# A change to a kernel

A Trainium2 kernel in raw Bass. Each change is traced through the code before it is run; then its result is given, and at the end why.

## The inputs

From the reference program:

~~~python
D_MODEL = 1024
BATCH = 1
SEQ = 256
DEPTH = 2
N_MEM = 256
N_MIXERS = 2
D_MIX = D_MODEL
XA_HEADS = 4
XA_HEAD_DIM = D_MODEL // 16
D_XA = XA_HEADS * XA_HEAD_DIM
D_TOK = D_MIX - D_XA
CONV_WIDTH = 3
ML_HEADS = 4
ML_HEAD_DIM = D_TOK // ML_HEADS
ML_CHUNK = 64
QK_CONV_WIDTH = 4
D_FF = 256 * int(math.ceil(8 * D_MODEL / 3 / 256))
LN_EPS = 1e-5
DEEPNORM_ALPHA = (2.0 * DEPTH) ** 0.25
DEEPNORM_BETA = (8.0 * DEPTH) ** -0.25
N_CONV_LAYERS = (DEPTH + 1) // 2
N_MLSTM_LAYERS = DEPTH // 2
D_IN_CONV = 3 * D_TOK + D_XA
D_IN_MLSTM = 4 * D_TOK + 2 * ML_HEADS + D_XA
DEPTH_2 = 1
CHUNK = 64
MAX_STREAM_CHUNKS = 64
POOL_WINDOWS = (2, 4, 8, 16)
POOL_GROUPS = len(POOL_WINDOWS)
D_POOL = D_MODEL // 2
POOL_GW = D_POOL // POOL_GROUPS
D_CONV = D_MODEL // 2
CONV_WIDTH_2 = 31
N_HEADS = 8
QK_NOPE = 64
QK_ROPE = 32
V_HEAD = 64
Q_LORA = 384
KV_LORA = 256
ROPE_THETA = 10000.0
Q_BLOCK = 128
N_BRANCH = 3
OFF_CONV = D_POOL
OFF_Q = OFF_CONV + 2 * D_CONV
N_EXPERTS = 16
def setup_inputs(seed=0):
    out = dict(first_inputs(seed))
    for name, value in second_inputs(seed + 1).items():
        if name != "x":
            out[name + "_2"] = value
    return out
def setup_inputs(seed=0):
    import zlib
    import numpy as np
    out = dict(_drawn_inputs(seed))
    spreads = {}
    factors = {'head_norm_g': 4.162,
     'b_gate_2': 2.727,
     'conv_b_2': 3.393,
     'conv_ln_g_2': 3.398,
     'conv_ln_b_2': 8.0,
     'q_norm_g_2': 8.0,
     'kv_norm_g_2': 4.369,
     'ln2_b_2': 2.796,
     'pool_scale_2': 5.841}
    for name, (base, spread) in spreads.items():
        noise = np.random.default_rng([zlib.crc32(name.encode()), seed]).standard_normal(out[name].shape)
        drawn = base * np.exp(spread * noise) if base else spread * noise
        out[name] = jnp.asarray(drawn.astype(out[name].dtype))
    for name, factor in factors.items():
        out[name] = (out[name] * factor).astype(out[name].dtype)
    return out
~~~

## The kernel

This version passes the check below. Parts that the changes do not touch are left out, as marked.

~~~python
import collections
import math
from contextlib import ExitStack
import numpy as np
import concourse.bass as bass
from concourse import mybir
from concourse.alu_op_type import AluOpType as ALU
D = 1024
T = 256
FF = 2816
NEXP = 16
NG = 4
# ... lines 13 to 20 left out
def weight_tiles():
    tiles = []
    def ffn(gate, up, down, gi, ui, di, chunks, up0, late=None):
# ... lines 24 to 33 left out
    def rows(name, idx, blocks, n0, n1, step=2):
        for k in range(0, blocks, step):
            tiles.append((name, idx, k, k + step, n0, n1))
# ... lines 37 to 54 left out
    tiles.append(("w_in_mlstm", (0,), 0, 8, 3072, 3080))
    tiles.append(("w_in_mlstm", (0,), 0, 8, 3080, 3336))
    rows("w_in_mlstm", (0,), 8, 1536, 2304)
    for j in range(3):
        for part in range(2):
            n = 768 * part + 256 * j
            tiles.append(("w_in_mlstm", (0,), 0, 8, n, n + 256))
    rows("w_in_mlstm", (0,), 8, 2304, 3072)
# ... lines 63 to 70 stand in the diff
            tiles.append(("w_in_2", (0,), 0, 8, n, n + 256))
    tiles.append(("w_uq_2", (0,), 0, 3, 0, 512))
    tiles.append(("w_uq_2", (0,), 0, 3, 512, 768))
    tiles.append(("w_ukv_2", (0,), 0, 2, 0, D))
    def gates(b):
        for j in range(4):
            n = 2208 + 1024 * b + 256 * j
            tiles.append(("w_in_2", (0,), 0, 8, n, n + 256))
# ... lines 79 to 91 left out
    for e in range(NEXP + 1):
        if e < NEXP:
            rows("exp_w_up_2", (0, e), 8, 0, D)
        if e:
            for n in range(2):
                tiles.append(("exp_w_down_2", (0, e - 1), 0, 4, 512 * n, 512 * n + 512))
    return tiles
def tile_width(t):
# ... lines 100 to 106 stand in the diff
    POFF[_n] = (_o, _o + _w)
    _o += _w
NPAR = _o
# ... lines 110 to 112 left out
AR = 10500
class Signal:
    def __init__(self, sem, step=1):
        self.sem, self.step, self.value, self.after, self.dry = sem, step, 0, {}, True
    def up(self, *events):
        self.value += self.step
        for event in events:
            self.after[event] = self.value
        return self.sem, self.step
    def at(self, *event):
        return self.sem, self.after.get(event, self.step) if self.dry else self.after[event]
    def now(self):
        return self.sem, max(self.value, self.step)
    def mark(self, *event):
        self.after[event] = self.value
    def knows(self, *event):
        return event in self.after
Pass = collections.namedtuple("Pass", "pe act dve whi_made wlo_made")
class Need:
    def __init__(self, e):
        self.e, self.met = e, {}
    def wait_ge(self, sem, value):
        if self.met.get(id(sem), 0) < value:
            self.e.wait_ge(sem, value)
            self.met[id(sem)] = value
# ... lines 138 to 144 left out
class Stream:
# ... lines 146 to 151 left out
    def tile(self, look=LOOK):
        self.upto(self.taken + look)
        self.taken += 1
    def ahead(self, look=LOOK):
        self.upto(self.taken + look - 1)
    def rows(self, ntile, hook={}, tail=False, opened=False):
        for group in row_groups(ntile, tail, opened):
            if not (opened and group[0] == 0):
                for i in range(len(group)):
                    self.tile(LOOK - i)
            for j in group:
                if j in hook:
                    hook[j]()
# ... lines 165 to 171 left out
def blocks(ap, n):
    return ap.rearrange("p (b n) -> p b n", n=n)
def flat3(z):
    return z.rearrange("p b n -> p (b n)")
# ... lines 176 to 179 left out
    def __init__(self, ar, at=0):
        self.ar, self.at = ar, at
    def take(self, n):
        self.at += n
        assert self.at <= AR, self.at
        return self.ar[:, self.at - n:self.at]
def program(nc, A, out):
# ... lines 187 to 190 left out
    with ctx:
        def sb(name, shape, dt=f32):
            return ctx.enter_context(nc.sbuf_tensor(name, shape, dt))
        def sem(name):
            return ctx.enter_context(nc.semaphore(name))
# ... lines 196 to 201 left out
        xhi, xlo = xs[:, 0, :, :], xs[:, 1, :, :]
        mhi = sb("mhi", [128, 8, T], f32r)
        mlo = sb("mlo", [128, 8, T], f32r)
# ... lines 205 to 208 left out
        par = sb("par", [128, NPAR])
# ... lines 210 to 219 left out
        cs = sb("cs", [128, 2, 2, 16])
        gsel = sb("gsel", [128, 2, T], f32r)
        tsel = sb("tsel", [128, 2, T], f32r)
        ar = sb("ar", [128, AR])
        bank_t = [ctx.enter_context(nc.psum_tensor(f"psw{i}", [128, 512], f32)) for i in range(4)]
        bank_t += [ctx.enter_context(nc.psum_tensor(f"psy{i}", [128, 512], f32)) for i in range(4)]
        def P(name, a=0, b=None):
            lo, hi = POFF[name]
            return par[:, lo + a:(hi if b is None else lo + b)]
        ident = P("ident")
        gbv = gb[:, :, :].rearrange("p a d -> p (a d)")
        pe, act, dve, pool = [Signal(sem(n)) for n in ("s_pe", "s_act", "s_dve", "s_pool")]
        whi_made, wlo_made = Signal(sem("s_whi")), Signal(sem("s_wlo"))
        pe2, act2, dve2 = [Signal(sem(n)) for n in ("o_pe", "o_act", "o_dve")]
        whi_made2, wlo_made2 = Signal(sem("o_whi")), Signal(sem("o_wlo"))
        main = Pass(pe, act, dve, whi_made, wlo_made)
        over = Pass(pe2, act2, dve2, whi_made2, wlo_made2)
        raw_in = [Signal(sem(f"s_raw{i}"), 16) for i in range(NR + 2)]
# ... lines 238 to 245 stand in the diff
            offs.append(offs[-1] + 128 * tile_width(t))
        main_tiles = len(tiles)
        expert0 = next(i for i, t in enumerate(tiles) if t[0] == "exp_w_up_2")
        offs = offs[:-1] + offs[expert0:-1]
        tiles = tiles + tiles[expert0:]
        more0 = next(i for i, t in enumerate(tiles) if t[0] == "w_router_2") + 5
# ... lines 252 to 255 left out
        place = {}
# ... lines 257 to 267 left out
        cosA = cs[:, 0, :, :]
        sinA = cs[:, 1, :, :]
# ... lines 270 to 276 left out
        arena = Arena(ar)
# ... lines 278 to 283 left out
        arena = Arena(ar)
# ... lines 285 to 305 left out
        gin = ar[:, 0:2 * D]
        arena = Arena(ar)
        va_s = ar[:, 0:1024].rearrange("p (t h n) -> p t h n", t=2, h=8)
        cq = arena.take(2 * 384).rearrange("p (t n) -> p t n", t=2)
        ck = arena.take(2 * 288).rearrange("p (t n) -> p t n", t=2)
        ss = arena.take(8)
        hfl = hf[:, :, :, :].rearrange("p a b n -> p (a b n)")
# ... lines 313 to 323 stand in the diff
        dwt = P("conv_dw").rearrange("p (b w) -> p b w", w=31)
        more = arena.take(2 * T)
# ... lines 326 to 331 stand in the diff
        G2 = [gb[:, s, 512 * h:512 * h + 512] for s in range(2) for h in range(2)]
        gate_t = (G0, G1, G2)
# ... lines 334 to 340 stand in the diff
        sq = zc[:, :, 0:256]
        pTr = kT[:, 0, :, :]
        pp = blocks(ar[:, 0:2 * D], D)
        arena = Arena(ar, 2 * D)
        pbc = arena.take(NG * T).rearrange("p (e n) -> p e n", e=NG)
        sel4 = arena.take(NG * 128)[0:NG].rearrange("p (e n) -> p e n", e=NG)
        earlier = arena.take(128)
# ... lines 348 to 390 left out
        def tensor(e):
# ... lines 392 to 394 left out
            def mm(o, l, rr, start, stop):
                return e.matmul(o, l, rr, start=start, stop=stop)
            def tr(o, i, n):
                return e.transpose(o, i, ident[0:n, 0:n])
            class Tile:
                def __init__(self, name, n0=None, made=wlo_made):
                    self.i = i = st["tile"]
                    t = tiles[i]
                    assert t[0] == name and (n0 is None or t[4] == n0), (t, name, n0)
                    st["tile"] += 1
                    self.kb, self.k0, self.n, self.made, self.cuts = t[3] - t[2], t[2], t[5] - t[4], made, part_cuts(t)
                    self.hi, self.lo = tile_views(i)
                def wait(self, k):
                    need.wait_ge(*self.made.at(self.i, sum(k >= c for c in self.cuts[1:])))
                def used(self):
                    return ("tile", self.i)
# ... lines 411 to 416 left out
            def bank(*key):
                st["bank"] += 1
                return claim((st["bank"] - 1) % 4, *key)
            def x_rows(n, t=None):
                def wait(k):
                    for t_ in range(2) if t is None else [t]:
                        need.wait_ge(*dve.at("xT", n, k // 4, t_))
                return wait
# ... lines 425 to 433 left out
            def pair(key, w, hi, lo, wait, m=128):
                b = bank(*key)
                for j in range(w.n // m):
                    ins = cols(b[0:m, 256 * j:256 * j + 256], w, m * j, m, hi, lo, wait)
                ins.then_inc(*pe.up(("bank", key), w.used()))
# ... lines 439 to 451 left out
            def rows_of(w, t, hi, lo, k0, mine, start, stop, wait, done=()):
                for i, outs in enumerate([[o] for o in mine] if stop else [mine]):
                    for k in range(w.kb):
                        w.wait(k)
                        wait(k0 + k)
                        lh, ll = hi[:, k0 + k, 128 * t:128 * t + 128], lo[:, k0 + k, 128 * t:128 * t + 128]
                        st_, en = start and k == 0, stop and k == w.kb - 1
                        for o, c0, c1 in outs:
                            mm(o, lh, w.hi[:, k, c0:c1], st_, False)
                        for o, c0, c1 in outs:
                            mm(o, lh, w.lo[:, k, c0:c1], False, False)
                        for o, c0, c1 in outs:
                            ins = mm(o, ll, w.hi[:, k, c0:c1], False, en)
                    if i < len(done):
                        ins.then_inc(*pe.up(*done[i]))
            def big_rows(tag, name, ntile, hi, lo, wait, splits=((0, 512), (512, 1024)), n0=None, hook={}, tail=False, opened=None):
# ... lines 468 to 470 left out
                for group in row_groups(ntile, tail, opened):
                    begun = opened and group[0] == 0
                    ws = opened["w"] if begun else [Tile(name, n0) for _ in group]
                    for t in range(1 if begun else 0, 2):
                        for j, w in zip(group, ws):
                            stop = j == ntile - 1
                            done = [[("y", tag, t, i)] for i in range(2)] if stop else [[]]
# ... lines 478 to 484 left out
            def open_half(f, ws, t, wait):
                b = bank("open", f, t)
                for i, w in enumerate(ws):
                    done = ([("bank", ("open", f, t))] if i else []) + ([w.used()] if t else [])
# ... lines 489 to 497 left out
            def ffn(f, n, opened=None):
# ... lines 499 to 521 left out
                ws = [Tile("ffn_w_down"), Tile("ffn_w_down")]
# ... lines 523 to 585 left out
            def mlstm_mixer():
# ... lines 587 to 604 left out
                def attend(h):
                    rows = [(192 * h, 192 * h + 128), (192 * h + 128, 192 * h + 192)] if h % 2 == 0 else [
# ... lines 607 to 673 left out
            open_half(3, opened, 0, x_rows(5, 0))
# ... lines 675 to 678 left out
            latents = {"w": [Tile("w_in_2"), Tile("w_in_2")], "y": [claim(4 + j, "y", "latent", j) for j in range(2)]}
            for j, w in enumerate(latents["w"]):
                rows_of(w, 0, xhi, xlo, w.k0, [(latents["y"][i][:, 0:c1 - c0], c0, c1) for i, (c0, c1) in enumerate(latent)], j == 0, False,
# ... lines 682 to 689 stand in the diff
                    need.wait_ge(*dve.at("lat", 1, i))
# ... lines 691 to 699 stand in the diff
                for t in range(2):
                    rows_of(w, t, mhi[:, 4:7, :], mlo[:, 4:7, :], 0, [(y[2 * t + i][:, 0:wdt], 0, wdt)], True, True,
                            lambda k: need.wait_ge(*dve.at("latT", 1, 1)), [[("uq", i), w.used()]] if t else ())
            y = [bank("y", "ukv", j) for j in range(4)]
            w = Tile("w_ukv_2")
            for t in range(2):
                rows_of(w, t, hhi[:, 0, :, :], hlo[:, 0, :, :], 0, [(y[2 * t + i][:, :], 512 * i, 512 * i + 512) for i in range(2)], True, True,
                        lambda k: need.wait_ge(*dve.at("latT", 1, 1)), [[("y", "ukv", t, 0)], [("y", "ukv", t, 1)] + ([w.used()] if t else [])])
            gate = {"n": 0}
            def gate_half():
                n, j, f = gate["n"] // 8, gate["n"] // 2 % 4, gate["n"] % 2
                gate["n"] += 1
                if f == 0:
                    gate["w"] = Tile("w_in_2", 2208 + 1024 * n + 256 * j)
                w, b = gate["w"], bank("gate", n, j, f)
                ins = cols(b[:, 0:256], w, 128 * f, 128, xhi, xlo, x_rows(6))
                ins.then_inc(*pe.up(("bank", ("gate", n, j, f)), *([w.used()] if f else [])))
            def project(name, hi, lo, wait, banks):
                for j in range(2):
                    w = Tile(name, 512 * j)
                    for f in range(4):
# ... lines 721 to 742 stand in the diff
                ins.then_inc(*pe.up(("bank", ("qkT", h))))
            def scores(h):
# ... lines 745 to 750 left out
            def turn_p(h):
# ... lines 752 to 755 left out
                ins.then_inc(*pe.up(("bank", ("pT", h))))
            def values(h):
# ... lines 758 to 762 left out
                need.wait_ge(*act.at("pT", h))
# ... lines 764 to 798 left out
            project("mla_proj_2", mhi[:, 0:4, :], mlo[:, 0:4, :], lambda k: need.wait_ge(*dve.at("headsT", 1)),
                    [claim(4 + j, "y", "mla", j) for j in range(4)])
            project("conv_proj_2", mhi[:, 4:8, :], mlo[:, 4:8, :], lambda k: need.wait_ge(*dve.at("convT")),
# ... lines 802 to 947 left out
        def scalar(e):
            need = Need(e)
            def took(key):
                return ("empty", key)
            def copy(o, i, **k):
                return e.activation(o, i, ACT.Copy, **k)
# ... lines 954 to 963 left out
            def from_bank(key, o, i, *events, **k):
                need.wait_ge(*pe.at("bank", key))
                copy(o, i(place[key]), **k).then_inc(*act.up(took(key), *events))
            def flat(b):
# ... lines 968 to 1058 left out
            def mlstm_mixer():
# ... lines 1060 to 1068 left out
                def weights(h):
# ... lines 1070 to 1073 left out
                    e.activation(wt[:, h, 256:384], b[:, 128:256], ACT.Exp, bias=ac[:, 1, h:h + 1],
                                 scale=-1.0).then_inc(*act.up(("decay", h), took(("decay", h))))
# ... lines 1076 to 1092 left out
                def states(h):
                    b = place["states", h]
                    need.wait_ge(*dve.at("den", h))
                    for t in range(2):
                        copy(hb[:, t, h, :], b[:, 256 * t:256 * t + 192],
                             scale=den[:, 1, h, t:t + 1]).then_inc(*act.up(("hb", h, t), *([took(("states", h))] if t else [])))
# ... lines 1099 to 1128 left out
            def rotary():
# ... lines 1130 to 1132 left out
                e.activation(cosA, cw[:, 3, :, :], ACT.Sin).then_inc(*act.up(("cs",)))
            need.wait_ge(*xT_in.at("xT"))
            copy(xhi[:, 0:4, :], xTr[:, 0:4, :]).then_inc(*act.up(("xhi", 0, 0, 0), ("xhi", 0, 0, 1)))
            w.upto(0)
            need.wait_ge(*xT2_in.at("xT"))
            copy(xhi[:, 4:8, :], xTr[:, 4:8, :]).then_inc(*act.up(("xhi", 0, 1, 0), ("xhi", 0, 1, 1)))
# ... lines 1139 to 1176 left out
            w.rows(4, opened=True)
            for t in range(2):
                need.wait_ge(*pe.at("y", "latent", t, 1))
                for i, wdt in ((0, 384), (1, 256)):
                    if t or i:
# ... lines 1182 to 1190 stand in the diff
                    copy(mhi[:, 4 + k, :] if i == 0 else hhi[:, 0, k, :], place["latentT", i, k][:, 0:256],
                         scale=P(g, k, k + 1)).then_inc(*act.up(("lathi", i, k)))
            for j in range(2):
                w.tile()
                w.tile()
                need.wait_ge(*pe.at("bank", ("glu", 1, j)))
# ... lines 1197 to 1202 stand in the diff
                for t in range(2):
                    o = qf[:, t, :, :].rearrange("p h n -> p (h n)")[:, 512 * i:512 * i + wdt]
                    copy(o, place["y", "uq", 2 * t + i][:, 0:wdt]).then_inc(*act.up(("qf", i, t), took(("y", "uq", 2 * t + i))))
            w.rows(1)
            for t in range(2):
                need.wait_ge(*pe.at("y", "ukv", t, 1))
                for i in range(2):
# ... lines 1210 to 1215 stand in the diff
                gate["n"] += 1
                if f == 0:
                    w.tile()
                blk = 8 * n + 2 * j + f
                need.wait_ge(*pe.at("bank", ("gate", n, j, f)))
                e.activation(gate_t[n][j][:, 256 * f:256 * f + 256], place["gate", n, j, f][:, 0:256], ACT.Identity if n else ACT.Sigmoid,
                             bias=P("b_gate", blk, blk + 1)).then_inc(*act.up(("gate", n, j), took(("gate", n, j, f))))
            def gate_sigmoid(n, j):
# ... lines 1224 to 1242 stand in the diff
                for t, (c0, c1) in enumerate(halves):
                    ins = e.activation(S[h % 3][:, c0:c1], S[h % 3][:, c0:c1], ACT.Exp, bias=mx_s[:, 2 * h + t:2 * h + t + 1],
# ... lines 1245 to 1259 left out
            for q in range(2):
                need.wait_ge(*pe.at("bank", ("headsT", q)))
                copy(mhi[:, 2 * q:2 * q + 2, :], blocks(place["headsT", q][:, :], 256)).then_inc(*act.up(("headshi", q)))
            gate_half()
            need.wait_ge(*dve.at("normed"))
            for k in range(4):
                e.activation(ca[:, k, :], ca[:, k, :], ACT.Silu, bias=P("conv_lb", k, k + 1),
                             scale=P("conv_g", k, k + 1)).then_inc(*act.up(("ca", k)))
# ... lines 1268 to 1271 left out
            copy(mhi[:, 4:8, :], ca).then_inc(*act.up(("convhi",)))
# ... lines 1273 to 1276 left out
            for i in range(2):
                w.tile()
                for j in (2 * i, 2 * i + 1):
                    need.wait_ge(*dve.at("sum", j))
                    copy(mhi[:, 2 * j:2 * j + 2, :], mgb[:, 2 * j:2 * j + 2, :]).then_inc(*act.up(("mergedhi", j)))
            need.wait_ge(*p_in.at("pT"))
            copy(hhi[:, 0, :, :], pTr).then_inc(*act.up(("pThi",)))
# ... lines 1284 to 1295 left out
            for t in range(2):
                need.wait_ge(*dve.at("x", 7, t, 1))
                copy((mhi, mlo)[0][:, :, :].rearrange("p b n -> p (b n)")[:, D * t:D * t + D], x[:, t, :]).then_inc(*act.up(("tokhi", t)))
            need.wait_ge(*pool.at("sel4"))
            copy(s_of, sel4).then_inc(*act.up(("s_of",)))
# ... lines 1301 to 1318 left out
                def up(ex):
                    for _ in range(4):
                        w.tile()
                    need.wait_ge(*s.pe.at("up", ex))
                    if ex > 1:
                        need.wait_ge(*s.dve.at("hT", ex - 2))
                    e.activation(flat3(hf[:, ex % 2, :, :]), place["egate", v, ex][:, :],
                                 ACT.Silu).then_inc(*s.act.up(("silu", ex), took(("egate", v, ex))))
                    w.ahead()
# ... lines 1328 to 1334 left out
                def take(c, n):
                    need.wait_ge(*s.pe.at("edown", 4 * c + 3, n))
                    if n and c == NG - 1:
                        need.wait_ge(*s.pe.at("edown", NEXP - 2, 1))
                    elif n:
                        need.wait_ge(*s.pe.at("back", c, 0, 1))
                    elif c:
                        need.wait_ge(*s.pe.at("back", c - 1, 1, 1))
                    copy(y_of(c, n)[0], place["ey", v, c, n][:, :]).then_inc(*s.act.up(("yhi", c, n)))
# ... lines 1344 to 1385 left out
        def vector(e):
            need = Need(e)
            def took(key):
                return ("empty", key)
# ... lines 1390 to 1399 left out
            def rest(lo, src, hi, event, scale=None):
                need.wait_ge(*act.at(*event))
                if scale is None:
                    return e.tensor_tensor(lo, src, hi.bitcast(f32), ALU.subtract)
                return e.scalar_tensor_tensor(out=lo, in0=src, scalar=scale, in1=hi.bitcast(f32), op0=ALU.mult, op1=ALU.subtract)
            def then(ins, *events):
                ins.then_inc(*dve.up(*events))
                need.wait_ge(*dve.now())
# ... lines 1408 to 1431 left out
                        then(e.tensor_tensor(corr[j], corr[j], place["up", f, c, j][:, 0:256], ALU.add), took(("up", f, c, j)))
# ... lines 1433 to 1511 left out
            def rotary():
# ... lines 1513 to 1517 left out
                    ins = e.tensor_scalar(ang[:, t, :], P("invf"), posf[:, t:t + 1], None, ALU.mult)
# ... lines 1519 to 1525 left out
                src = ang
                for c in (C1, C2, C3):
                    then(e.scalar_tensor_tensor(out=rr, in0=kk, scalar=-c, in1=src, op0=ALU.mult, op1=ALU.add))
                    src = rr
# ... lines 1530 to 1538 left out
            def scale(l):
# ... lines 1540 to 1591 left out
                        ins = e.tensor_scalar(gs[:, i, :], b[0:4, 256 * i:256 * i + 256], P("b_gates", i, i + 1)[0:4], None, ALU.add)
# ... lines 1593 to 1712 left out
            need.wait_ge(*act.at("cs"))
# ... lines 1714 to 1722 left out
                then(e.tensor_tensor(kr[:, t, 16:32], tmp[:, 2, 0:16], tmp[:, 3, 0:16], ALU.add), ("kr", t))
            for j in range(2):
                w.tile()
            for i, nb, g in ((0, 3, "q_g"), (1, 2, "kv_g")):
                for k in range(nb):
                    hi, lo = (mhi[:, 4 + k, :], mlo[:, 4 + k, :]) if i == 0 else (hhi[:, 0, k, :], hlo[:, 0, k, :])
                    rest(lo, place["latentT", i, k][:, 0:256], hi, ("lathi", i, k),
                         P(g, k, k + 1)).then_inc(*dve.up(("latT", i, k), took(("latentT", i, k))))
# ... lines 1731 to 1742 left out
            for j in range(2):
# ... lines 1744 to 1747 left out
                need.wait_ge(*pool.at("zc"))
                e.tensor_tensor(zc[:, 2 * j:2 * j + 2, 30:286], blocks(sg, 256), blocks(place["glu", 0, j][:, :], 256),
# ... lines 1750 to 1760 stand in the diff
                    w.tile()
                gate["n"] += 1
# ... lines 1763 to 1771 stand in the diff
            conv_some(4)
            for i in range(2):
# ... lines 1774 to 1777 left out
                    e.tensor_tensor(G0[j], G0[j], place["y", "pool", j][:, :], ALU.mult).then_inc(*dve.up(("m0", j), took(("y", "pool", j))))
                    conv_some(3)
# ... lines 1780 to 1787 stand in the diff
                    ins = e.tensor_reduce(mx_s[:, 2 * h + t:2 * h + t + 1], S[i][:, c0:c1], X, ALU.max, negate=True)
                ins.then_inc(*dve.up(("mx_s", h)))
            for step in range(12):
                if 0 <= step - 1 < 8:
                    scores(step - 1)
                gate_half()
# ... lines 1794 to 1804 left out
            e.tensor_tensor(ca, ca, place["mean",][:, 0:256].unsqueeze(1).to_broadcast([128, 4, 256]),
                            ALU.subtract).then_inc(*dve.up(("centred",), took(("mean",))))
# ... lines 1807 to 1823 left out
            rest(mlo[:, 4:8, :], ca, mhi[:, 4:8, :], ("convhi",)).then_inc(*dve.up(("convT",)))
# ... lines 1825 to 1840 left out
            rest(hlo[:, 0, :, :], pTr, hhi[:, 0, :, :], ("pThi",)).then_inc(*dve.up(("pT",)))
# ... lines 1842 to 1894 left out
            def experts(v, s):
# ... lines 1896 to 1915 left out
                def up(ex):
                    for _ in range(4):
                        w.tile()
                    hs = flat3(hf[:, ex % 2, :, :])
                    need.wait_ge(*s.act.at("silu", ex))
                    need.wait_ge(*s.dve.at("wsl", ex // 8))
                    e.scalar_tensor_tensor(out=hs, in0=place["eup", v, ex][:, :], scalar=wsl[:, ex:ex + 1], in1=hs, op0=ALU.mult,
                                           op1=ALU.mult).then_inc(*s.dve.up(("h", ex), took(("eup", v, ex))))
                    w.ahead()
                def turn_h(ex):
                    hi, lo = hT_of(ex)
# ... lines 1927 to 1929 left out
                def take(c, n):
                    hi, lo = y_of(c, n)
                    need.wait_ge(*s.act.at("yhi", c, n))
                    e.tensor_tensor(lo, place["ey", v, c, n][:, :], hi.bitcast(f32),
                                    ALU.subtract).then_inc(*s.dve.up(("ysplit", c, n), took(("ey", v, c, n))))
                    if n == 0:
                        need.wait_ge(*act.at("pbc", c // 2))
                        placed()
                        if c > 1:
                            need.wait_ge(*s.pe.at("back", c - 2, 1, 1))
                        e.tensor_scalar(tsel[:, c % 2, :], pbc[:, c, :], col[:, 0:1], None, ALU.is_equal).then_inc(*s.dve.up(("T", c)))
# ... lines 1941 to 2010 left out
        def gpsimd(e):
            need = Need(e)
            def then(ins, *events):
                ins.then_inc(*pool.up(*events))
                need.wait_ge(*pool.now())
            def load_gb(n, k):
                e.dma_start(gbv, A["ln"][k:k + 1, :].broadcast_to((128, 2 * D))).then_inc(*gb_in.up(("gb", n)))
# ... lines 2018 to 2044 left out
            e.dma_start(hn, A["rows"][:, 24:792].broadcast_to((128, 768))).then_inc(*hn_in.up(("hn",)))
# ... lines 2046 to 2071 left out
            load_gb(5, 5)
            for t in range(2):
# ... lines 2074 to 2079 stand in the diff
            rstd_of(6, 1)
# ... lines 2081 to 2118 stand in the diff
            e.dma_start(pTr, blocks(A["pT"][:, :], T)).then_inc(*p_in.up(("pT",)))
            for j in range(4):
# ... lines 2121 to 2160 left out
        def sync(e):
            need = Need(e)
            def load(i, c0=0, c1=None, landed=None):
                w = tile_width(tiles[i])
                src = A["ws"][offs[i]:offs[i] + 128 * w].rearrange("(p c) -> p c", c=w)
# ... lines 2166 to 2171 left out
                e.dma_start(raw_t[slot[i]][:, c0:c1], src[:, c0:c1]).then_inc(*(landed or raw_in[slot[i]]).up(("raw", i)))
# ... lines 2173 to 2211 left out
            for t in range(2):
                for h in range(2):
                    need.wait_ge(*dve.at("x", 8, t, h))
                    e.dma_start(half_of(ov, t, h), half_of(x, t, h)).then_inc(*out_in.up(("out", t, h)))
            need.wait_ge(*out_in.at("out", 1, 1))
        for engine in (tensor, scalar, vector, gpsimd, sync):
# ... lines 2218 to 2220 left out
        with nc.Block() as block:
            @block.sync
            def _(e):
                sync(e)
            @block.scalar
            def _(e):
                scalar(e)
            @block.vector
            def _(e):
                vector(e)
            @block.gpsimd
            def _(e):
                gpsimd(e)
            @block.tensor
            def _(e):
# ... lines 2236 to 2241 left out
def token_major_T(a):
    tok, f = a.shape
    return np.ascontiguousarray(a.T.reshape(f // 128, 128, tok).transpose(1, 0, 2).reshape(128, -1))
def lay_out(inputs):
    a = {k: np.asarray(v) for k, v in inputs.items()}
    parts = []
    for name, idx, k0, k1, n0, n1 in weight_tiles():
# ... lines 2249 to 2251 left out
    ws = np.concatenate(parts)
    par = np.zeros((128, NPAR), np.float32)
    def put(name, v):
        lo, hi = POFF[name]
        par[:v.shape[0], lo:hi] = v.reshape(v.shape[0], -1)
# ... lines 2257 to 2263 left out
    put("pool_scale", feature_major(a["pool_scale_2"][0]))
    put("q_g", feature_major(a["q_norm_g_2"][0]))
    put("kv_g", feature_major(a["kv_norm_g_2"][0]))
    put("pool_w", np.ascontiguousarray(a["pool_w_2"][0].transpose(1, 0, 2)))
    put("ident", np.eye(128, dtype=np.float32))
    mask = np.zeros((128, 384), np.float32)
    mask[0:64, 64:128] = -1e30
# ... lines 2271 to 2287 stand in the diff
    from concourse.bass_utils import run_bass_kernel_spmd as _run
    nc = _bacc.Bacc("TRN2", target_bir_lowering=False, num_devices=1)
    arrays, aps = {}, {}
    for name, a in lay_out(inputs).items():
        a = np.ascontiguousarray(a)
# ... lines 2293 to 2298 left out
~~~

## The check

Each version is built for the chip and then run in the instruction-level simulator with its race detector on. The run must end, and the outputs must be finite and agree with the reference within bounds. A version can fail by a data race, a semaphore race, a deadlock, NaN or inf, wrong values, a read of memory that it has not written, or a refusal by the build. The simulator fills memory that was never written with NaN and refuses most reads of bytes that still belong to an earlier tile.

## Change 1, to the kernel above

~~~diff
--- before.py
+++ after.py
@@ -63,8 +63,7 @@
     mixed(1)
     first_ffn(1, 1)
     rows("w_in_2", (0,), 8, 1536, 2208)
-    for j in range(2):
-        tiles.append(("w_in_2", (0,), 0, 8, 256 * j, 256 * j + 256))
+    rows("w_in_2", (0,), 8, 0, 512, 4)
     for j in range(2):
         for part in range(2):
             n = 512 + 512 * part + 256 * j
@@ -100,7 +99,7 @@
     return (t[3] - t[2]) * (t[5] - t[4])
 PARAMS = [("conv_w", 18), ("qkconv", 48), ("conv_dw", 124), ("conv_b", 4), ("conv_g", 4), ("conv_lb", 4),
           ("b_gate", 24), ("pool_scale", 4), ("q_g", 3), ("kv_g", 2), ("pool_w", 512),
-          ("ident", 128), ("mask", 384), ("cnt", 64), ("invf", 16), ("b_gates", 2)]
+          ("ident", 128), ("mask", 384), ("invf", 16), ("b_gates", 2)]
 POFF = {}
 _o = 0
 for _n, _w in PARAMS:
@@ -238,8 +237,9 @@
         half_in, par_in, brow_in, pos_in, x_in, xT_in, xT2_in, mem_in, p_in, gb_in, gbin_in, hn_in, out_in = [
             Signal(sem(n), 16) for n in ("s_half", "s_par", "s_brow", "s_pos", "s_x", "s_xT", "s_xT2", "s_mem", "s_p", "s_gb",
                                          "s_gbin", "s_hn", "s_out")]
+        means_in = Signal(sem("s_means"), 16)
         every = [pe, act, dve, pool, whi_made, wlo_made, pe2, act2, dve2, whi_made2, wlo_made2, *raw_in, half_in, par_in,
-                 brow_in, pos_in, x_in, xT_in, xT2_in, mem_in, p_in, gb_in, gbin_in, hn_in, out_in]
+                 brow_in, pos_in, x_in, xT_in, xT2_in, mem_in, p_in, gb_in, gbin_in, hn_in, out_in, means_in]
         tiles = weight_tiles()
         offs = [0]
         for t in tiles:
@@ -313,11 +313,11 @@
         junk = hfl[:, 512:896]
         tmp = arena.take(4 * 128).rearrange("p (s n) -> p s n", s=4)
         kr = arena.take(2 * 32).rearrange("p (t n) -> p t n", t=2)
-        up_ = arena.take(4 * 272).rearrange("p (b n) -> p b n", b=4)
-        up_wsum = ar[:, arena.at - 4 * 272:arena.at + 4 * 272]
-        wsum = arena.take(4 * 272).rearrange("p (b n) -> p b n", b=4)
-        wt2 = arena.take(4 * 272).rearrange("p (b n) -> p b n", b=4)
-        pooled = [wt2[:, g, :] if g % 2 == 0 else wsum[:, g, :] for g in range(4)]
+        up_wsum = arena.take(2048)
+        up_ = blocks(up_wsum[:, 0:1024], 512)
+        pooled = blocks(up_wsum[:, 1024:2048], 256)
+        wt2 = arena.take(1024)
+        roped = wt2.rearrange("p (s t h n) -> p s t h n", s=4, t=2, h=8)
         zc = arena.take(4 * 286).rearrange("p (b n) -> p b n", b=4)
         ca = kT[:, :, :, :].rearrange("p a b n -> p (a b) n")
         sg = hfl[:, 0:512]
@@ -326,6 +326,7 @@
         qf = arena.take(2 * 768).rearrange("p (t h n) -> p t h n", t=2, h=8)
         kf = r[:, :, 0:768].rearrange("p t (h n) -> p t h n", h=8)
         mg = arena.take(8 * T)
+        means = mg[:, 0:4 * 384].rearrange("p (g n) -> p g n", g=4)
         mgb = mg.rearrange("p (b n) -> p b n", b=8)
         G0 = [mg[:, 512 * j:512 * j + 512] for j in range(4)]
         G1 = [flat3(z[:, s, :, :]) for z in (vm, hf) for s in range(2)]
@@ -334,7 +335,7 @@
         qkT = [r[0:96, :, 768:1024], blocks(up_wsum[0:96, 1536:2048], 256)]
         S = [up_wsum[:, 0:384], up_wsum[:, 384:768], tmp.rearrange("p s n -> p (s n)")[:, 0:384]]
         pTb = [up_wsum[:, 768 + 384 * i:1152 + 384 * i] for i in range(2)]
-        ob_s = flat3(wt2)[:, 0:1024].rearrange("p (t n) -> p t n", t=2)
+        ob_s = wt2.rearrange("p (t n) -> p t n", t=2)
         mx_s, sm_s, ri_s = arena.take(16), arena.take(16), arena.take(16)
         halves = ((0, 128), (128, 384))
         ones, dg, vc = more[:, 0:128], more[:, 128:384], more[:, 384:388]
@@ -682,8 +683,12 @@
                         x_rows(6, 0))
             turned(6, 1)
             big_rows("latent", "w_in_2", 4, xhi, xlo, lambda j, k: x_rows(6)(k), latent, opened=latents)
+            rows_p = [bank("pool", t) for t in range(2)]
             for j in range(2):
-                pair(("pool", j), Tile("w_in_2", 256 * j), xhi, xlo, x_rows(6))
+                w = Tile("w_in_2", 0)
+                for t in range(2):
+                    done = ([("bank", ("pool", t))] if j else []) + ([w.used()] if t else [])
+                    rows_of(w, t, xhi, xlo, w.k0, [(rows_p[t][:, :], 0, 512)], j == 0, j == 1, x_rows(6), [done] if done else ())
             for i, o, nb in ((0, cq, 3), (1, ck, 2)):
                 for k in range(nb):
                     b = bank("latentT", i, k)
@@ -691,9 +696,28 @@
                     for t in range(2):
                         ins = tr(b[:, 128 * t:128 * t + 128], o[:, t, 128 * k:128 * k + 128], 128)
                     ins.then_inc(*pe.up(("bank", ("latentT", i, k))))
+            def pool_means():
+                for i in range(2):
+                    b = bank("pooled", i)
+                    need.wait_ge(*act.at("up", 1))
+                    need.wait_ge(*means_in.at("means"))
+                    for f in range(2):
+                        g, c = 2 * i + f, 256 * f
+                        mm(b[:, c:c + 256], up_[:, 0, 128 * g:128 * g + 128], means[:, g, 0:256], True, False)
+                        ins = mm(b[:, c + 128:c + 256], up_[:, 1, 128 * g:128 * g + 128], means[:, g, 256:384], False, True)
+                    ins.then_inc(*pe.up(("bank", ("pooled", i))))
+            def pool_groups():
+                for i in range(2):
+                    b = bank("poolw", i)
+                    need.wait_ge(*act.at("pooled", i))
+                    for f in range(2):
+                        g = 2 * i + f
+                        ins = mm(b[:, 256 * f:256 * f + 256], P("pool_w", 128 * g, 128 * g + 128), pooled[:, g, :], True, True)
+                    ins.then_inc(*pe.up(("bank", ("poolw", i))))
             for j in range(2):
                 pair(("glu", 0, j), Tile("w_in_2", 512 + 256 * j), xhi, xlo, x_rows(6))
                 pair(("glu", 1, j), Tile("w_in_2", 1024 + 256 * j), xhi, xlo, x_rows(6))
+                (pool_means, pool_groups)[j]()
             y = [claim(4 + j, "y", "uq", j) for j in range(4)]
             for i, wdt in ((0, 512), (1, 256)):
                 w = Tile("w_uq_2", 512 * i)
@@ -721,22 +745,14 @@
                         blk = 4 * j + f
                         ins = cols(banks[blk // 2][:, 256 * (blk % 2):256 * (blk % 2) + 256], w, 128 * f, 128, hi, lo, wait)
                     ins.then_inc(*pe.up(("projected", name, j), w.used()))
-            for _ in range(4):
-                gate_half()
-            for g in range(4):
-                b = bank("poolw", g)
-                need.wait_ge(*pool.at("pooled", g))
-                ins = mm(b[:, 0:256], P("pool_w", 128 * g, 128 * g + 128), pooled[g][:, 16:272], True, True)
-                ins.then_inc(*pe.up(("bank", ("poolw", g))))
-            for _ in range(4):
+            for _ in range(8):
                 gate_half()
             project("pool_proj_2", mhi[:, 0:4, :], mlo[:, 0:4, :], lambda k: need.wait_ge(*dve.at("poolT", 3)),
                     [claim(4 + j, "y", "pool", j) for j in range(4)])
             def turn_qk(h):
                 b = bank("qkT", h)
-                need.wait_ge(*pool.at("rope", 1))
+                need.wait_ge(*dve.at("rope"))
                 need.wait_ge(*act.at("kf", 1))
-                need.wait_ge(*pool.at("kr", 1))
                 for n, src in enumerate((qf, kf)):
                     for t in range(2):
                         ins = tr(b[0:96, 256 * n + 128 * t:256 * n + 128 * t + 128], src[:, t, h, :], 128)
@@ -1182,9 +1198,10 @@
                         need.wait_ge(*act.at("squares", t if i else 0, 0 if i else 1))
                     e.activation(junk[:, 0:wdt], place["y", "latent", 2 * t + i][:, 0:wdt], ACT.Square,
                                  accum_out=ss[:, 2 * t + i:2 * t + i + 1]).then_inc(*act.up(("squares", t, i)))
-            for j in range(2):
-                w.tile()
-                from_bank(("pool", j), up_[:, 2 * j:2 * j + 2, 16:272], lambda b: blocks(b[:, :], 256), ("up", j))
+            w.tile()
+            w.tile()
+            for t in range(2):
+                from_bank(("pool", t), up_[:, t, :], flat, ("up", t))
             for i, nb, g in ((0, 3, "q_g"), (1, 2, "kv_g")):
                 for k in range(nb):
                     need.wait_ge(*pe.at("bank", ("latentT", i, k)))
@@ -1197,6 +1214,15 @@
                 if j:
                     need.wait_ge(*dve.at("zc", 0))
                 e.activation(sg, place["glu", 1, j][:, :], ACT.Sigmoid).then_inc(*act.up(("sg", j), took(("glu", 1, j))))
+                for i in range(2):
+                    if j == 0:
+                        from_bank(("pooled", i), pooled[:, 2 * i:2 * i + 2, :], lambda b: blocks(b[:, :], 256), ("pooled", i))
+                    else:
+                        need.wait_ge(*pe.at("bank", ("poolw", i)))
+                        for f in range(2):
+                            g = 2 * i + f
+                            copy(mhi[:, g, :], place["poolw", i][:, 256 * f:256 * f + 256],
+                                 scale=P("pool_scale", g, g + 1)).then_inc(*act.up(("poolhi", i)))
             for i, wdt in ((0, 512), (1, 256)):
                 w.tile()
                 need.wait_ge(*pe.at("uq", i))
@@ -1210,6 +1236,8 @@
                     yv = place["y", "ukv", 2 * t + i][:, :].rearrange("p (h n) -> p h n", h=4)
                     copy(kf[:, t, 4 * i:4 * i + 4, 0:64], yv[:, :, 0:64])
                     copy(va_s[:, t, 4 * i:4 * i + 4, :], yv[:, :, 64:128]).then_inc(*act.up(("kf", t), took(("y", "ukv", 2 * t + i))))
+                need.wait_ge(*dve.at("kr", t))
+                copy(kf[:, t, :, 64:96], kr[:, t, :].unsqueeze(1).to_broadcast([128, 8, 32])).then_inc(*act.up(("kf", t)))
             gate = {"n": 0}
             def gate_half():
                 n, j, f = gate["n"] // 8, gate["n"] // 2 % 4, gate["n"] % 2
@@ -1224,19 +1252,14 @@
                 o = gate_t[n][j]
                 need.wait_ge(*act.at("gate", n, j))
                 e.activation(o, o, ACT.Sigmoid).then_inc(*act.up(("gates", n, j)))
-            for _ in range(4):
-                gate_half()
-            for g in range(4):
-                need.wait_ge(*pe.at("bank", ("poolw", g)))
-                copy(mhi[:, g, :], place["poolw", g][:, 0:256], scale=P("pool_scale", g, g + 1)).then_inc(*act.up(("poolhi", g)))
-            for _ in range(4):
+            for _ in range(8):
                 gate_half()
             for _ in range(2):
                 w.tile()
             def turn_qk(h):
                 if h > 1:
                     need.wait_ge(*pe.at("bank", ("scores", h - 2)))
-                need.wait_ge(*pe.at("bank", ("poolw", 3)))
+                need.wait_ge(*pe.at("bank", ("poolw", 1)))
                 from_bank(("qkT", h), qkT[h % 2], lambda b: blocks(b[0:96, :], 256), ("qkT", h))
             def scores(h):
                 need.wait_ge(*dve.at("mx_s", h))
@@ -1750,11 +1773,23 @@
                                 ALU.mult).then_inc(*dve.up(("zc", j), took(("glu", 0, j))))
                 if j == 0:
                     conv_some(12)
+            for g in range(4):
+                rest(mlo[:, g, :], place["poolw", g // 2][:, 256 * (g % 2):256 * (g % 2) + 256], mhi[:, g, :], ("poolhi", g // 2),
+                     P("pool_scale", g, g + 1)).then_inc(*dve.up(("poolT", g), *([took(("poolw", g // 2))] if g % 2 else [])))
             for i in range(2):
                 w.tile()
                 conv_some(6)
             w.rows(1)
             conv_some(6)
+            need.wait_ge(*act.at("qf", 1, 1))
+            x1, x2 = qf[:, :, :, 64:80], qf[:, :, :, 80:96]
+            cb_ = cosA.unsqueeze(2).to_broadcast([128, 2, 8, 16])
+            sb_ = sinA.unsqueeze(2).to_broadcast([128, 2, 8, 16])
+            for i, (a, c) in enumerate(((x1, cb_), (x2, sb_), (x2, cb_), (x1, sb_))):
+                ins = e.tensor_tensor(roped[:, i, :, :, :], a, c, ALU.mult)
+            then(ins)
+            e.tensor_tensor(x1, roped[:, 0, :, :, :], roped[:, 1, :, :, :], ALU.subtract)
+            e.tensor_tensor(x2, roped[:, 2, :, :, :], roped[:, 3, :, :, :], ALU.add).then_inc(*dve.up(("rope",)))
             gate = {"n": 0}
             def gate_half():
                 if gate["n"] % 2 == 0:
@@ -1763,9 +1798,6 @@
             for _ in range(4):
                 gate_half()
                 conv_some(5)
-            for g in range(4):
-                rest(mlo[:, g, :], place["poolw", g][:, 0:256], mhi[:, g, :], ("poolhi", g),
-                     P("pool_scale", g, g + 1)).then_inc(*dve.up(("poolT", g), took(("poolw", g))))
             for _ in range(4):
                 gate_half()
                 conv_some(4)
@@ -1780,8 +1812,7 @@
             def scores(h):
                 i = h % 3
                 need.wait_ge(*pe.at("bank", ("scores", h)))
-                need.wait_ge(*pe.at("bank", ("pT", h - 3) if h > 2 else ("poolw", 3)))
-                need.wait_ge(*pool.at("rope", 1))
+                need.wait_ge(*pe.at("bank", ("pT", h - 3) if h > 2 else ("poolw", 1)))
                 then(e.scalar_tensor_tensor(out=S[i], in0=place["scores", h][:, 0:384], scalar=96.0 ** -0.5, in1=P("mask"), op0=ALU.mult,
                                             op1=ALU.add), took(("scores", h)))
                 for t, (c0, c1) in enumerate(halves):
@@ -2074,6 +2105,7 @@
                 need.wait_ge(*dve.at("xT", 5, 0, t))
                 need.wait_ge(*dve.at("xT", 5, 1, t))
             e.dma_start(gin, A["ln"][6:7, :].broadcast_to((128, 2 * D))).then_inc(*gbin_in.up(("gin",)))
+            e.dma_start(means, A["means"][:, :].rearrange("p (g n) -> p g n", g=4)).then_inc(*means_in.up(("means",)))
             rstd_of(5.5, 0)
             rstd_of(6, 0)
             rstd_of(5.5, 1)
@@ -2081,38 +2113,8 @@
             need.wait_ge(*dve.at("ms"))
             e.tensor_tensor(ss[:, 4:8], ss[:, 0:4], mhalf[:, 0:4], ALU.pow).then_inc(*pool.up(("rms",)))
             normed(6)
-            then(e.memset(up_[:, :, 0:16], 0.0))
-            need.wait_ge(*act.at("up", 1))
-            for g in range(4):
-                src, lo = up_[:, g, :], 0
-                bufs = [wsum[:, g, :], wt2[:, g, :]]
-                for s in range(g + 1):
-                    step, dst = 1 << s, bufs[s % 2]
-                    lo += step
-                    then(e.tensor_tensor(dst[:, lo:272], src[:, lo:272], src[:, lo - step:272 - step], ALU.add))
-                    src = dst
-                o = pooled[g]
-                then(e.tensor_tensor(o[:, 16:32], src[:, 16:32], P("cnt", 16 * g, 16 * g + 16), ALU.mult))
-                then(e.tensor_scalar(o[:, 32:272], src[:, 32:272], 1.0 / (2 << g), None, ALU.mult))
-                e.tensor_tensor(o[:, 16:272], o[:, 16:272], up_[:, g, 16:272], ALU.subtract).then_inc(*pool.up(("pooled", g)))
             e.memset(zc[:, :, 0:30], 0.0).then_inc(*pool.up(("zc",)))
             e.memset(ones, 1.0 / 512).then_inc(*pool.up(("ones",)))
-            need.wait_ge(*act.at("qf", 1, 1))
-            need.wait_ge(*act.at("cs"))
-            need.wait_ge(*dve.at("kr", 1))
-            for t in range(2):
-                x1, x2 = qf[:, t, :, 64:80], qf[:, t, :, 80:96]
-                tv = [tmp[:, s, :].rearrange("p (h n) -> p h n", h=8) for s in range(4)]
-                cb_ = cosA[:, t, :].unsqueeze(1).to_broadcast([128, 8, 16])
-                sb_ = sinA[:, t, :].unsqueeze(1).to_broadcast([128, 8, 16])
-                for o, a, c in ((tv[0], x1, cb_), (tv[1], x2, sb_), (tv[2], x2, cb_), (tv[3], x1, sb_)):
-                    ins = e.tensor_tensor(o, a, c, ALU.mult)
-                then(ins)
-                then(e.tensor_tensor(x1, tv[0], tv[1], ALU.subtract))
-                then(e.tensor_tensor(x2, tv[2], tv[3], ALU.add), ("rope", t))
-            for t in range(2):
-                need.wait_ge(*pe.at("y", "ukv", 1, 1))
-                e.tensor_copy(kf[:, t, :, 64:96], kr[:, t, :].unsqueeze(1).to_broadcast([128, 8, 32])).then_inc(*pool.up(("kr", t)))
             need.wait_ge(*dve.at("vc"))
             e.tensor_tensor(vc[:, 2:4], vc[:, 0:2], mhalf[:, 0:2], ALU.pow).then_inc(*pool.up(("vc",)))
             need.wait_ge(*dve.at("convT"))
@@ -2271,17 +2273,19 @@
     mask[0:64, 128 + 192:384] = -1e30
     put("mask", mask)
     put("b_gates", a["b_gates"][0].reshape(2, 4).T)
-    cnt = np.zeros((128, 4, 16), np.float32)
-    for g in range(4):
-        cnt[:, g, :] = 1.0 / np.minimum(np.arange(16) + 1, 2 << g)
-    put("cnt", cnt)
     invf = np.power(np.float32(10000.0), -np.arange(0, 32, 2, dtype=np.float32) / np.float32(32))
     put("invf", np.tile(invf.astype(np.float32), (128, 1)))
     g = [a["ln_g"][l, j] for l in range(2) for j in range(3)] + [a["ln_in_g_2"], a["ln1_g_2"][0], a["ln2_g_2"][0]]
     b = [a["ln_b"][l, j] for l in range(2) for j in range(3)] + [a["ln_in_b_2"], a["ln1_b_2"][0], a["ln2_b_2"][0]]
     ln = np.stack([np.concatenate([p, q]) for p, q in zip(g, b)])
     rows = np.concatenate([a["b_gates"][0], a["router_bias_2"], a["head_norm_g"][0].reshape(-1)])[None, :]
-    return {"ws": ws, "par": par, "ln": ln, "rows": np.ascontiguousarray(rows), "x": a["x"], "xT": token_major_T(a["x"][0]),
+    means = np.zeros((4, 256, 256), np.float32)
+    for g in range(4):
+        for t in range(256):
+            means[g, max(0, t + 1 - (2 << g)):t + 1, t] = np.float32(1) / np.float32(min(t + 1, 2 << g))
+            means[g, t, t] -= 1
+    means = np.concatenate([means[:, 0:128], means[:, 128:, 128:]], axis=2).transpose(1, 0, 2).reshape(128, -1)
+    return {"ws": ws, "par": par, "means": np.ascontiguousarray(means), "ln": ln, "rows": np.ascontiguousarray(rows), "x": a["x"], "xT": token_major_T(a["x"][0]),
             "memT": token_major_T(a["mem"][0]), "pT": token_major_T(a["p_2"][0, 0]), "pos": a["positions_2"].reshape(2, 128).T}
 def kernel(**inputs):
     import concourse.bacc as _bacc
~~~

### Trace

1. The diff, in order.
 - `weight_tiles`: two `w_in_2` column tiles (8 x 256) become two row tiles (4 x 512) over columns 0:512.
 - `PARAMS` drops `cnt`.
 - `means_in` is added, also to `every`.
 - Arena: `up_wsum` is 2048 wide, with `up_` [128,2,512] and `pooled` [128,4,256] inside; `wt2` is 1024, `roped` is a view of it.
 - `means` lies in `mg[:, 0:1536]`; `ob_s` is reshaped.
 - PE: pool rows become token-major; `pool_means` and `pool_groups` follow the glu pairs; the old `poolw` loop goes; `turn_qk` waits on `dve` "rope".
 - ACT: `up` and `poolhi` copies move; `pooled` copies are added; `kr` is copied into `kf`.
 - DVE: `poolT` moves earlier; the rotation of `qf` is added.
 - Pool: `means` DMA added; window sums, rotation and `kr` copy removed.
 - Host: `means` added, `cnt` removed.

2. Tiles. `rows(..., 8, 0, 512, 4)` gives (0,4,0,512) and (4,8,0,512), width 4*512 = 2048, equal to 8*256. Two tiles replace two, so later indices hold. Each `Tile("w_in_2", 0)` matches `t[4] == 0`; `kb` is 4, `k0` is 0 then 4.

3. PE pool rows by hand. j=0,t=0: start on bank 0, no increment. j=0,t=1: start on bank 1, `w.used()`. j=1,t=0: continues bank 0, stop, ("bank",("pool",0)). j=1,t=1: bank 1, stop, bank and used. The two open groups lie in different banks, so by the Trainium skill's PSUM page neither start clears the other's bits. `x_rows(6)` waits for both token halves of the block. Output is [128 tokens, 512], which `up_[:, t, :]` takes.

4. Means matrix. For g=0, t=0: row 0 gets 1/1, minus 1, so 0, as up - up. For t=255: rows 254:256 get 1/2 and the diagonal -1/2. The host joins rows 0:128 (256 columns) and rows 128:256, columns 128:256 (128 columns), 384 per group. PE multiplies `up_[:, 0, ...]` with `means[:, g, 0:256]` and `up_[:, 1, ...]` with 256:384 into columns 128:256. Tokens 128 and up contribute nothing to outputs 0:128, so the result is complete.

5. Do the flags spoil a sum? The start on columns 0:256 sets their bits; the second product adds on 128:256. Then f=1 starts on 256:512 and clears bits of the whole bank, but f=0 needs no further addition. The data stay. Closed.

6. Bank rotation. With base s: pool s, s+1; latentT s+2, s+3, s, s+1, s+2; glu s+3, s; pooled s+1, s+2; glu s+3, s; poolw s+1, s+2; ukv s+3, s, s+1, s+2. Each has a releaser: pool and pooled by `from_bank`, latentT by DVE, glu by DVE and ACT, poolw by `took(("poolw", g // 2))` at odd g. The names in the releases match the claims.

7. Cycle? PE `pool_means` waits act "up" 1, which ACT issues after the latent squares. ACT then copies latentT, takes sg 0, then pooled 0 and 1. PE glu(0,1) needs s+3 free: DVE zc 0, needing sg 0 and pool "zc". The latter now follows `normed(6)` directly. ACT sg 1 waits zc 0; poolw waits act "pooled". DVE poolT waits "poolhi" before it goes on, and ACT's poolw copies need only PE. The back-to-back `w.tile()` calls before the pool copies could need the first pool tile used by PE; that tile needs no ACT release after this point. No cycle.

8. Could ACT and DVE read one poolw bank together? `("poolhi", i)` is marked twice and keeps the later value, so DVE's first `rest` on a bank follows both ACT reads. Engines are emitted one after another, with a dry setting in `at`, so the last mark is what DVE sees. Columns 256*(g%2) agree with PE's.

9. Arena addresses: cq 0, ck 768, ss 1344, tmp 1352, kr 1864, up_wsum 1928:3976, wt2 3976:5000, zc to 6144, more to 6656, qf to 8192, mg to 10240, small to 10288, below AR 10500. `roped` is 4*2*8*16 = 1024, exact.

10. Reuse of up_wsum. `S[0]`, `S[1]` overwrite `up_`; DVE waits ("poolw", 1), later on PE than `pool_means`. `pTb` and `qkT[1]` overwrite `pooled`; ACT waits ("poolw", 1) in `turn_qk`. `ob_s` lies on `roped`; values come after `turn_qk`, which waits "rope". `tmp` loses its Pool user, so dropping the rope wait from `scores` leaves no reader there.

11. The overlap of `gin` 0:2048 with `up_` at 1928: ACT's write follows PE on `x_rows(6)`. The old `up_` also began at 1928 and `cq` also lies under `gin`, so the extent is not new.

12. `means` lifetime. PE waits `means_in` at 16; gates write mg later, behind a PE bank event issued after `pool_means`, and the skill's TensorE page has matmuls complete in program order. The DMA write: Pool has waited on `xT` 5 for both halves, as for `gin`. Which earlier buffers reach ar 8192:9728 is decided in left-out lines; the printed wait places the DMA after the mixer.

13. Rotation. `qf[:, :, :, 64:80]`, the broadcast cos with strides 16,0,1, and `roped[:, i]` are each [128,2,8,16], three free dims. Does the last product race the updates? `then(ins)` waits for DVE's latest count before subtract and add. The two write disjoint columns and read `roped`. "cs" was waited earlier on DVE; qf comes by ("qf",1,1), the last ACT qf copy. PE waits "rope".

14. `kr`: ACT waits dve ("kr", t), issued before the `latT` rests on DVE, then copies a zero-step broadcast into `kf[:, t, :, 64:96]`; PE waits the final ("kf", 1). All 96 columns are written.

15. Early `mhi[:, 0:4]` and `mlo[:, 0:4]` writes: latents live at 4:7, and earlier readers precede x 6. `poolT` 3 still guards the projection. On Pool, the moved `zc` and `ones` memsets follow the wait on dve "ms", itself after the latent squares, hence after x 6. The dropped `cnt` has no remaining `P("cnt")`.

16. Weighing: no printed line gives a fault. The riskiest new access is the early `means` DMA into `mg`; the `xT` 5 waits before it and the `means_in` wait on PE close what is printed, with older users of that range unseen. The forecast is a pass.

Verdict before the run: it passes the check (chance of passing: 77 in 100).

### Result

The version passed the check.

## Why change 1 passed

A near version failed with a data race:

~~~text
PsumBankConflict: PSUM bank conflict (core 0): DVE READ(psw2) and the earlier Activation READ(psw2) both use PSUM bank 2, partitions 0-31, and nothing orders them: the earlier instruction is Activation instruction #859 and engine DVE is only synchronized with Activation instructions through #858.
Prior Instruction I-2458 : ACT Activation out=[dt.float32r@mhi_set+256:[[2048, 128], [1, 256]]] in=[dt.float32@psw2_set+256:[[512, 128], [1, 256]], 0, dt.float32@par_set+227:[[1277, 128], [1, 1]], 0] func=ActivationFunctionType.Copy  update:S[s_act]++1
[cut]
~~~

From that version to this one:

~~~diff
--- before.py
+++ after.py
@@ -1223,5 +1223,5 @@
                             g = 2 * i + f
                             copy(mhi[:, g, :], place["poolw", i][:, 256 * f:256 * f + 256],
-                                 scale=P("pool_scale", g, g + 1)).then_inc(*act.up(("poolhi", g)))
+                                 scale=P("pool_scale", g, g + 1)).then_inc(*act.up(("poolhi", i)))
             for i, wdt in ((0, 512), (1, 256)):
                 w.tile()
@@ -1775,5 +1775,5 @@
                     conv_some(12)
             for g in range(4):
-                rest(mlo[:, g, :], place["poolw", g // 2][:, 256 * (g % 2):256 * (g % 2) + 256], mhi[:, g, :], ("poolhi", g),
+                rest(mlo[:, g, :], place["poolw", g // 2][:, 256 * (g % 2):256 * (g % 2) + 256], mhi[:, g, :], ("poolhi", g // 2),
                      P("pool_scale", g, g + 1)).then_inc(*dve.up(("poolT", g), *([took(("poolw", g // 2))] if g % 2 else [])))
             for i in range(2):
~~~

ACT and DVE both read each `poolw` bank. ACT copies two groups from bank i, at columns 0:256 and 256:512, and DVE's `rest` reads those columns for `mlo`. The Trainium skill's PSUM page has two engines on one bank and quadrant collide even for two reads and disjoint columns, so waiting for the matching columns is not enough.

The line that keeps it right is `.then_inc(*act.up(("poolhi", i)))`. `up` runs for f=0 and f=1 under one key and `self.after[event] = self.value` keeps the later value, so `rest` with `("poolhi", g // 2)` waits for both ACT reads of the bank.

The near version used `("poolhi", g)` on both sides. Its message names the ACT read of psw2+256, scale at par+227. `pool_scale` starts at par 226, so this is the copy of group 1, instruction #859. DVE was synchronized only through #858, likely the copy of group 0. The unnamed DVE instruction is likely the `rest` of group 0, which needed only that copy.

The bank's release for reuse is separate: DVE gives `took(("poolw", g // 2))` at odd g, after both its reads. The simulator's pass settles nothing about the chip; the chip is not run.

The trace in hindsight. The forecast was right. Step 8 decided it: the doubled mark makes DVE's first `rest` on a bank follow both ACT reads, which is exactly what the near version lacked.



Some closings rested on left-out lines: step 7 on how far the weight stream looks ahead, step 12 on the earlier users of columns 8192:9728, and step 15 on "earlier readers precede x 6" and on where "ms" is signalled. The result shows that the checker found no fault in those places; it does not show which unseen line protects them.

To carry over. When a change packs two results into one PSUM bank and two engines read it, check that the second engine waits for the first engine's last read of the bank, not only for the read of its own columns.
